# A change to a kernel

A Trainium2 kernel in raw Bass. Each change is traced through the code before it is run; then its result is given, and at the end why.

## The inputs

From the reference program:

~~~python
D_MODEL = 1024
BATCH = 1
SEQ = 512
DEPTH = 2
RG_WIDTH = D_MODEL // 2
RG_BLOCKS = 8
RG_BLOCK = RG_WIDTH // RG_BLOCKS
CONV_WIDTH = 4
RG_C = 8.0
GLA_HEADS = 4
GLA_VDIM = D_MODEL // 2
GLA_KDIM = GLA_VDIM // 2
GLA_HK = GLA_KDIM // GLA_HEADS
GLA_HV = GLA_VDIM // GLA_HEADS
GLA_LOWRANK = 16
GLA_GATE_TAU = 16.0
GLA_CHUNK = 64
EVEN_IN = 2 * RG_WIDTH + 2 * GLA_KDIM + 2 * GLA_VDIM + GLA_LOWRANK
MIX_WIDTH = RG_WIDTH + GLA_VDIM
FOX_HEADS = 16
FOX_HD = D_MODEL // FOX_HEADS
FOX_BLOCK = 128
ODD_IN = 4 * D_MODEL + FOX_HEADS
D_FF = 4 * D_MODEL
N_EVEN = (DEPTH + 1) // 2
N_ODD = DEPTH // 2
ALPHA = (2 * DEPTH) ** 0.25
BETA = (8 * DEPTH) ** -0.25
LN_EPS = 1e-5
RMS_EPS = 1e-6
HEAD_DIM = 64
ATTN_SCALE = HEAD_DIM ** -0.5
ROPE_THETA = 10000.0
Q_BLOCK = 128
NEG_INF = -1e30
NORM_EPS = 1e-6
A_HEADS = D_MODEL // (4 * HEAD_DIM)
A_KV_HEADS = max(1, A_HEADS // 2)
A_WINDOW = 128
B_HEADS = D_MODEL // (4 * HEAD_DIM)
B_KV_HEADS = 1
CMP_STRIDE = 16
SLC_LEN = 64
def setup_inputs(seed=0):
    out = dict(first_inputs(seed))
    for name, value in second_inputs(seed + 1).items():
        if name != "x":
            out[name + "_2"] = value
    return out
def setup_inputs(seed=0):
    import zlib
    import numpy as np
    out = dict(_drawn_inputs(seed))
    spreads = {}
    factors = {'ev_conv_b': 3.51,
     'ev_rg_ba': 54.325,
     'ev_rg_bx': 37.568,
     'ev_gla_w_up': 3.088,
     'ev_gla_b_up': 8.0,
     'ev_gla_norm_g': 6.621,
     'od_b_f': 37.488,
     'od_q_norm_g': 8.0,
     'od_k_norm_g': 8.0,
     'mlp_b1': 3.945,
     'mlp_b2': 2.772,
     'ada_b_2': 3.769,
     'attn_sinks_2': 8.0,
     'cmp_k_w1_2': 4.316,
     'cmp_k_w2_2': 4.387,
     'cmp_pe_k_2': 8.0,
     'cmp_pe_v_2': 8.0,
     'gdn_norm_2': 2.7}
    for name, (base, spread) in spreads.items():
        noise = np.random.default_rng([zlib.crc32(name.encode()), seed]).standard_normal(out[name].shape)
        drawn = base * np.exp(spread * noise) if base else spread * noise
        out[name] = jnp.asarray(drawn.astype(out[name].dtype))
    for name, factor in factors.items():
        out[name] = (out[name] * factor).astype(out[name].dtype)
    return out
~~~

## The kernel

This version passes the check below. Parts that the changes do not touch are left out, as marked.

~~~python
import collections
import numpy as np
import concourse.bass as bass
from concourse import mybir
from concourse.alu_op_type import AluOpType as ALU
P = 128
D = 1024
T = 512
KT = D // P
NTB = T // P
RING = 4
NSPLIT = 3
# ... lines 13 to 17 left out
NEG = -1e30
# ... lines 19 to 33 left out
class Columns:
    def __init__(self, items):
        self.at, self.n = {}, 0
        for name, width in items:
# ... lines 38 to 45 stand in the diff
                ("fox_bf", 1), ("fox_qg", 1), ("fox_kg", 1), ("mlp_b1", 64), ("mlp_b2", 16), ("c2", 8),
                ("final", 8)])
VEC2 = Columns([("norm_mix", 8), ("norm_ffn", 8), ("conv_w", 48), ("gdn_norm", 1), ("sinks", 4),
                ("A_log", 4), ("dt_bias", 4), ("pe_k", 16), ("pe_v", 16)])
def constants():
    out = np.zeros((P, CONST.n), np.float32)
    def put(name, a, rows=P):
        c, w = CONST.at[name]
        out[:rows, c:c + w] = np.asarray(a, np.float32).reshape(rows, w)
    r, c = np.arange(P)[:, None], np.arange(P)[None, :]
    same = r // 64 == c // 64
    put("ident", r == c)
    put("ones", np.ones((P, P)))
    put("mean", np.full((P, P), 1.0 / D))
    put("one64", same)
    put("mean64", same / 64.0)
    put("tri", same & (r <= c))
    rot = np.zeros((P, P))
    for h in (0, 64):
        for d in range(32):
            rot[h + 32 + d, h + d] = -1.0
            rot[h + d, h + 32 + d] = 1.0
# ... lines 68 to 76 stand in the diff
    put("chunk_reset", np.broadcast_to(t % 64 != 0, (P, T)))
    inv = (1.0 / (10000.0 ** (np.arange(0, 64, 2, dtype=np.float32) / 64))).astype(np.float32)
    ang = (t.astype(np.float32)[None, :] * inv[:, None]).astype(np.float32)
    put("cos", np.tile(np.cos(ang), (4, 1)))
    put("sin", np.tile(np.sin(ang), (4, 1)))
    ends = np.arange(N_CMP) * 16 + 31
    valid = ends[None, None, :] <= (np.arange(NTB)[None, :, None] * P + np.arange(P)[:, None, None])
    put("cmp_add", np.where(valid, 0.0, NEG))
# ... lines 85 to 87 left out
def causal_rows():
    out = np.zeros((P, T), np.float32)
    out[:, T - P:] = np.where(np.arange(P)[None, :] <= np.arange(P)[:, None], 0.0, NEG)
# ... lines 91 to 100 left out
def panels_of(w):
    k, n = w.shape
    pk, pn = -k % D, -n % P
# ... lines 104 to 117 left out
    def put(w, *keys):
        panels = panels_of(np.asarray(w))
        per = len(panels) // len(keys)
        assert per * len(keys) == len(panels), keys
        for n, key in enumerate(keys):
            data[key] = list(panels[n * per:(n + 1) * per])
# ... lines 124 to 131 left out
        for half in range(2):
# ... lines 133 to 156 left out
    for half in range(2):
# ... lines 158 to 189 left out
    two = lambda g: np.concatenate([g, g])[:, None]
# ... lines 191 to 216 left out
        for half in range(2):
# ... lines 218 to 246 left out
class Ledger:
# ... lines 248 to 254 left out
    def step(self, name, by=1):
        sem = self.sem(name)
        self.value[name] += by
        return sem, by
    def mark(self, name, *event, by=1):
        sem = self.sem(name)
        self.value[name] += by
        self.also(name, *event)
        return sem, by
    def also(self, name, *event):
        assert event not in self.made, event
        self.made[event] = (name, self.value[name])
    def last(self, name):
        return self.sem(name), self.value[name]
    def at(self, *event):
        if not self.table:
            return self.sem("unknown"), 1
        name, value = self.table[event]
        return self.sem(name), value
def build(nc, io, table):
    ev = Ledger(nc, table)
    at, mark, step, last = ev.at, ev.mark, ev.step, ev.last
# ... lines 277 to 287 left out
    U = sb("work", [P, KT, T])
    UHI = sb_alias("in_high", nc.sbuf_base, [P, KT, T], F32R)
    ULO = sb("in_low", [P, KT, T], F32R)
    U2 = sb_alias("work_2", nc.sbuf_base, [P, KT, T], F32)
    M = sb("mixer_out", [P, KT, T])
    H = sb("hidden", [P, 32, T])
# ... lines 294 to 305 left out
    COL = sb("columns", [P, 256])
# ... lines 307 to 309 left out
    def const(name, rows=P):
        c, w = CONST.at[name]
        return C[0:rows, c:c + w]
# ... lines 313 to 318 left out
    ident, ones = const("ident"), const("ones")
    EPS = {1e-5: const("eps")[:, 0:1], 1e-6: const("eps")[:, 1:2]}
    R = TMP[:, 0, 0:T]
    LNG, LNS, RB = (COL[:, 88 + 8 * z:96 + 8 * z] for z in range(3))
# ... lines 323 to 329 stand in the diff
    u_split = lambda k: (UHI[:, k, :], ULO[:, k, :])
    h_split = lambda k: (HSPLIT[:, 0, k, :], HSPLIT[:, 1, k, :])
    STAGE = 16
# ... lines 333 to 335 left out
    split_panels = [n for n, key in enumerate(KEYS) if key[0] not in WHOLE]
    split_turn = {n: i for i, n in enumerate(split_panels)}
    ada_panels = {key[1]: n for n, key in enumerate(KEYS) if key[0] == "ada"}
# ... lines 339 to 367 left out
    tok = wide(AV, 3).rearrange("p (b c) -> p b c", b=NTB)
# ... lines 369 to 371 left out
    ngc, brow, crow = gc, gl, lnq
    c4 = lambda ap: ap.rearrange("p (b h) -> p b h", b=NTB)
    xw = lambda ap: ap.rearrange("p (j n) -> p j n", j=16)
    hid = PT[:, 1, 0:4 * 32].rearrange("p (w m n) -> p w m n", w=2, m=2)
# ... lines 376 to 382 stand in the diff
    glast = COL[:, 32:64]
    ulo = lambda n: U2[:, n, :]
    gw = lambda e, n: ulo(n) if e == 0 else U[:, n, :]
    ga = lambda h: (B[0], B[6])[h % 2]
    gb_ = lambda h: (B[1], B[7])[h % 2]
    def split_tile(l, ahead_, h):
        z = (hyb_turn(l) + ahead_) % NSPLIT
# ... lines 390 to 396 stand in the diff
    v_new = (heads(5), heads(7))
    decay = glast.rearrange("p (h c) -> p h c", h=GH)
    def fox_items():
        items = []
        for hp in range(KT):
            q, k_ = (fox_tile(hp, z) for z in (0, 1))
            for b in reversed(range(NTB)):
                w_ = (b + 1) * P
                for e in range(2):
                    hr = slice(64 * e, 64 * e + 64)
# ... lines 407 to 410 left out
    def hyb_items():
        items = []
        add, mul, c0 = const("cmp_add"), const("cmp_mul"), CONST.at["band"][0]
        for hp in range(2):
            for b in range(NTB):
# ... lines 416 to 424 left out
        for hp in range(2):
            for b in range(NTB):
# ... lines 427 to 429 left out
                causal = const("chunk_reset")[:, T - w_:T]
                halves = [(slice(64 * e, 64 * e + 64), B[5][64 * e:64 * e + 64, b * P:w_]) for e in range(2)]
                for hr, out in halves:
                    items.append(dict(q=H[hr, BQ + hp, b * P:w_], k=kcmp[hr, :], width=N_CMP, gates=gates(0), out=out,
                                      mask=add[:, cols], valid=mul[:, cols], v=[vcmp], start=True, stop=False))
                for hr, out in halves:
                    items.append(dict(q=H[hr, BQR + hp, b * P:w_], k=H[hr, KS2, 0:w_], width=w_, gates=gates(1), out=out,
                                      mask=causal, v=[vsw[:, c, 0:64] for c in range(b + 1)], start=False, stop=False))
                for hr, out in halves:
                    items.append(dict(q=H[hr, BQR + hp, b * P:w_], k=H[hr, KW2, 0:w_], width=w_, gates=gates(2), out=out,
                                      mask=causal, v=[vsw[:, c, 64:128] for c in range(b + 1)], start=False, stop=True))
# ... lines 441 to 443 left out
    def delta_steps():
        out = []
        for pair in range(2):
            hs = (2 * pair, 2 * pair + 1)
            out += [(name, h) for name in ("rows", "tok", "kk") for h in hs] + [("xt", hs)]
            for k in range(1, 5):
                out += [("p", hs, k)] + [("q", h, k) for h in hs]
            out += [("p", hs, 5), ("last", hs)] + [("uw", h) for h in hs]
        for c in range(8):
            out += [("scan", c), ("kv", c)]
        return out
    HYB_SLOTS, FOX_SLOTS = 34, 34
    STEPS = {(1 + n // 2, n % 2): what for n, what in enumerate(delta_steps())}
    assert len(STEPS) <= 2 * (HYB_SLOTS - 1)
# ... lines 458 to 463 left out
    def tensor_program():
# ... lines 465 to 474 left out
        def gemm(key, x, ktiles=KT, ready=None):
            bank = gemm_bank(key)
# ... lines 477 to 545 left out
        def even():
# ... lines 547 to 579 left out
            for m in range(2):
                pe.wait_ge(*at("gla_ke", m))
                if m == 0:
                    pe.wait_ge(*at("v_out", NTB - 1))
# ... lines 584 to 632 left out
        def paired_attention(name, items, probs, turn_banks, slots, begin, fill, out_free):
            n = len(items) // 2
            for d in range(slots):
# ... lines 636 to 656 left out
                for z in range(2):
                    if z:
                        fill(d, 1)
                    if 1 <= d <= n:
                        i = 2 * d - 2 + z
                        w, bank = items[i]["width"], turn_banks[i % len(turn_banks)]
# ... lines 663 to 669 left out
        def fox():
            gemm(("fl",), u_split, ready=lambda k: ("norm_out", "ln", 1, k))
            gemm_tok(("fv", 0), 4, 2, 512, ("fv", 0), B[4:8])
            def norm(hp, z):
                bank = gemm_bank(("fnorm", hp, z))
# ... lines 675 to 695 left out
            def out_free(d):
                if d % 4 == 0:
                    if d == 0:
                        pe.wait_ge(*at("fv_out", 1, NTB - 1))
# ... lines 700 to 702 left out
        def hybrid(l):
# ... lines 704 to 746 left out
            pe.wait_ge(*at("tok_out", l, NTB - 1))
# ... lines 748 to 823 left out
            paired_attention(("hyb", l), hyb_items(), HYB_PROBS, [B[4]], HYB_SLOTS, begin, fill, out_free)
        def delta_step(l, name, *which):
            if name == "rows":
                h, = which
# ... lines 828 to 841 stand in the diff
                ins.then_inc(*mark("tensor_gdn", "gdn_tok", l, h))
            elif name == "kk":
                h, = which
# ... lines 845 to 894 stand in the diff
                o, ck, ST2, bo = 64 * (c % 2), chunk(c), state[c % 2], B[6 + c % 2]
                pe.wait_ge(*at("scan_state", l, c))
                if c == 0:
                    pe.wait_ge(*at("gdn_uw", l, 3))
                for h in range(GH):
                    ins = pe.matmul(B[0][o:o + 64, h * P:h * P + P], wt(l, h)[:, ck], ST2[:, h, :], start=True, stop=True)
# ... lines 901 to 903 left out
                for h in range(GH):
                    pe.matmul(bo[:, h * 64:h * 64 + 64], ST2[:, h, :], H[:, h, ck], start=(h == 0), stop=False,
                              skip_group_check=True)
            elif name == "kv":
                c, = which
                b, o, ck, VN, bo = c // 2, 64 * (c % 2), chunk(c), v_new[c % 2], B[6 + c % 2]
                pe.wait_ge(*at("scan_vnew", l, c))
                if c < 7:
                    for h in range(GH):
                        ins = pe.matmul(B[1][:, h * P:h * P + P], H[o:o + 64, KDEC + h, blk(b)], VN[o:o + 64, h, :],
# ... lines 914 to 920 stand in the diff
        even()
        project(lambda m: ("even_out", m), 0, lambda k: ("even_low", k))
        layer_norm(0)
# ... lines 924 to 933 left out
    def vector_program():
        prepared = 0
        def low(n):
            z = split_turn[n] % NSPLIT
            v.wait_ge(*at("high", n))
            v.tensor_tensor(WLO[:, z, :], ring[:, n % RING, :], WHI[:, z, :].bitcast(F32),
                            ALU.subtract).then_inc(*mark("weights_low", "low", n))
# ... lines 941 to 956 left out
        def softplus_neg(sem, out, x, tmp, event):
# ... lines 958 to 960 left out
            v.tensor_tensor(out, tmp, out, ALU.subtract).then_inc(*mark(sem, "softplus_neg", event))
            v.wait_ge(*last(sem))
        def conv4(sem, src, tile, wcol, bias, event):
            v.tensor_scalar(tile, src[:, 0:T], wcol(0), bias, ALU.mult,
                            ALU.add if bias is not None else ALU.bypass).then_inc(*step(sem))
# ... lines 966 to 969 left out
        def partial_sum(sem, total, tiles, m, event):
            if 1 <= m <= KT - 3:
                if ev.value.get(sem):
                    v.wait_ge(*last(sem))
                v.tensor_tensor(total, tiles(0) if m == 1 else total, tiles(m), ALU.add).then_inc(
# ... lines 975 to 979 left out
        def residual(key, i, m, event):
            prepare(ahead(key))
            v.wait_ge(*at("evicted", key))
            v.scalar_tensor_tensor(X[:, m, :], X[:, m, :], ALPHA, TMP[:, m % 2, 0:T], ALU.mult,
                                   ALU.add).then_inc(*mark("residual", *event))
        def gated(key, m, gcol_, event):
            prepare(ahead(key))
            v.wait_ge(*at("gemm", key))
            v.scalar_tensor_tensor(X[:, m, :], B_of(key)[:, :], gcol_[:, m:m + 1], X[:, m, :], ALU.mult,
                                   ALU.add).then_inc(*mark("residual", "evicted", key))
            ev.also("residual", *event)
        def layer_norm(i, gcol_, bcol, mod):
            v.wait_ge(*at("ln_mean", i, KT - 1))
            for k in range(KT):
                v.wait_ge(*at("res", i, k))
                v.tensor_tensor(X[:, k, :], X[:, k, :], B[2][:, :], ALU.subtract).then_inc(
                    *mark("vector_norm", "ln_centre", i, k))
            if mod is not None:
# ... lines 998 to 1001 left out
                v.tensor_tensor(LNS, LNS, mod[:, 0:8], ALU.add).then_inc(*mark("modulations", "ln_shift", i))
# ... lines 1003 to 1010 left out
        def norm_split(event, gain, shift):
            def tile_low(k):
                v.wait_ge(*at("norm_high", *event, k))
                v.scalar_tensor_tensor(ULO[:, k, :], H[:, STAGE + k, :], shift(k), UHI[:, k, :].bitcast(F32), ALU.add,
                                       ALU.subtract).then_inc(*mark("vector_norm", "norm_out", *event, k))
# ... lines 1016 to 1024 left out
        def input_low(k, src, high, event):
            v.wait_ge(*at(*high))
            v.tensor_tensor(ULO[:, k, :], src, UHI[:, k, :].bitcast(F32), ALU.subtract).then_inc(
                *mark("vector_norm", *event))
        def hidden_low(at_, tmp, high, event):
            v.wait_ge(*at(*high))
            v.tensor_tensor(HSPLIT[:, 1, at_, :], tmp, HSPLIT[:, 0, at_, :].bitcast(F32), ALU.subtract).then_inc(
                *mark("vector_mlp", *event))
        def mlp(l, i, mod):
            for half in range(2):
                for j in range(HALF):
# ... lines 1036 to 1039 left out
                    v.tensor_tensor(h, h, h, ALU.mult).then_inc(*mark("vector_mlp", "up_square", l, half, j))
                    hidden_low(j, h, ("up_high", l, half, j), ("up_low", l, half, j))
                if half == 0:
# ... lines 1043 to 1047 left out
                    v.tensor_tensor(gb, gb, RB, ALU.add).then_inc(*mark("modulations", "mlp_gate", l))
# ... lines 1049 to 1097 left out
                v.tensor_tensor_scan(bc, const("chunk_reset"), la, 0.0, ALU.mult, ALU.add).then_inc(
                    *mark(sem, "gla_cum", m))
# ... lines 1100 to 1158 left out
        def paired_attention(name, items, probs, turn_banks, slots, bias, fill, end):
            n, sem = len(items) // 2, "vector_attention"
            for d in range(slots):
# ... lines 1162 to 1195 left out
                if 1 <= d <= n:
                    i = 2 * d - 1
                    w, bank = items[i]["width"], turn_banks[i % len(turn_banks)]
# ... lines 1199 to 1228 left out
                v.tensor_tensor(part, part, const("causal"), ALU.add).then_inc(*step("vector_attention"))
# ... lines 1230 to 1250 left out
        def hybrid(l):
# ... lines 1252 to 1260 left out
            def rope(key, dst):
# ... lines 1262 to 1265 left out
                v.tensor_tensor(TMP[:, 1, 0:T], B[2][:, :], const("sin"), ALU.mult).then_inc(*mark(sem, "rope_sin", key))
                v.tensor_tensor(dst, rope_raw(key), const("cos"), ALU.mult).then_inc(*step(sem))
                v.wait_ge(*last(sem))
                v.tensor_tensor(dst, dst, TMP[:, 1, 0:T], ALU.add).then_inc(*mark(sem, "rope", key))
# ... lines 1270 to 1276 left out
            def windows(which, src, pos):
                x, base = H[:, XK + which, 0:16 * N_CMP], M[:, src, :]
                v.wait_ge(*at("evicted", (("kc", "vc")[which], l)))
                for jp in range(16):
                    v.tensor_scalar(x[:, jp * N_CMP:(jp + 1) * N_CMP], base[:, 2 * jp:2 * jp + 16 * (N_CMP - 1) + 1:16],
                                    vec2(pos, jp, jp + 1), None, ALU.add).then_inc(
# ... lines 1283 to 1299 left out
            for b in range(NTB):
                v.tensor_tensor(x[:, b, :], sm[:, b, 12:16], vec2("dt_bias"), ALU.add).then_inc(*step(sem))
# ... lines 1302 to 1305 left out
            for b in range(NTB):
                v.scalar_tensor_tensor(x[:, b, :], c4(gc)[:, b, :], -1.0, COL[:, 84:88], ALU.mult, ALU.mult).then_inc(
                    *(mark(sem, "gcol", l) if b == NTB - 1 else step(sem)))
# ... lines 1309 to 1329 left out
            if l == 0:
                v.wait_ge(*at("causal"))
# ... lines 1332 to 1375 left out
        def delta_columns(l, part):
            sem = "vector_gdn"
            if part == 0:
                v.wait_ge(*at("l2_ln", l))
                v.wait_ge(*at("decay_sums", l))
                v.scalar_tensor_tensor(bege, lnk, -0.5, gc, ALU.mult, ALU.add).then_inc(*step(sem))
                v.tensor_tensor(COL[:, 64:80], lnq, lnk, ALU.subtract).then_inc(*step(sem))
                v.wait_ge(*last(sem))
                v.scalar_tensor_tensor(crow, lnq, -0.5, gc, ALU.mult, ALU.add).then_inc(*step(sem))
                v.wait_ge(*last(sem))
                v.scalar_tensor_tensor(ngc, lnk, -0.5, gc, ALU.mult, ALU.subtract).then_inc(*step(sem))
                v.wait_ge(*last(sem))
                v.tensor_tensor(gle, gl, ngc, ALU.add).then_inc(*mark(sem, "gdn_exponents", l))
            else:
                v.wait_ge(*at("gdn_exp", l))
                v.tensor_tensor(bege, bege, beta, ALU.mult).then_inc(*step(sem))
                v.tensor_tensor(brow, brow, beta, ALU.mult).then_inc(*mark(sem, "gdn_cols", l))
# ... lines 1393 to 1440 stand in the diff
            elif name == "q":
# ... lines 1442 to 1454 stand in the diff
                    v.wait_ge(*at("gdn_uwt", l, 3))
                    v.memset(state[0], 0.0).then_inc(*mark(sem, "scan_state", l, 0))
            elif name == "scan":
                c, = which
                b, o, VN = c // 2, 64 * (c % 2), v_new[c % 2]
                v.wait_ge(*at("scan_w", l, c))
                v.tensor_tensor(VN[o:o + 64, :, :], H[o:o + 64, UT:UT + GH, blk(b)],
                                B[0][o:o + 64, :].rearrange("p (h e) -> p h e", h=GH), ALU.subtract).then_inc(
                                    *mark(sem, "scan_vnew", l, c))
                if c < 7:
                    v.tensor_tensor(state[(c + 1) % 2], state[c % 2], decay[:, :, c:c + 1].broadcast_to([P, GH, P]),
# ... lines 1466 to 1468 left out
            elif name == "kv":
                c, = which
                if c < 7:
                    after_c = state[(c + 1) % 2]
                    v.wait_ge(*at("scan_kv", l, c))
                    v.tensor_tensor(after_c, after_c, B[1][:, :].rearrange("p (h e) -> p h e", h=GH), ALU.add).then_inc(
# ... lines 1475 to 1479 left out
        v.tensor_scalar(scales, scales, 1.0, None, ALU.add).then_inc(*step("modulations"))
        scales = V1[:, c0 + 96:c0 + 192].rearrange("p (s x) -> p s x", x=24)[:, :, 8:16]
        v.tensor_scalar(scales, scales, 1.0, None, ALU.add).then_inc(*step("modulations"))
        v.wait_ge(*last("modulations"))
        for n in range(4):
            for k in (2 * n, 2 * n + 1):
# ... lines 1486 to 1488 left out
                v.tensor_scalar(H[:, STAGE + k, :], X[:, k, :], MODS[:, 8 + k:9 + k], MODS[:, k:k + 1], ALU.mult,
                                ALU.add).then_inc(*mark("vector_start", "u_stage", k))
# ... lines 1491 to 1511 left out
    def scalar_program():
        prepared = 0
        def high(n):
# ... lines 1515 to 1518 left out
            s.activation(WHI[:, i % NSPLIT, :], ring[:, n % RING, :], ACT.Copy).then_inc(*mark("weights_high", "high", n))
# ... lines 1520 to 1530 left out
        def evict_blocks(gemm_event, last_panel, banks, dst, width, event):
            prepare(ahead(last_panel))
            s.wait_ge(*at(*gemm_event))
            for b in range(NTB):
                s.activation(dst(b), banks[b][:, 0:width], ACT.Copy).then_inc(*mark("scalar_evict", *event, b))
        def input_high(k, src, ready, event):
            s.wait_ge(*at(*ready))
            s.activation(UHI[:, k, :], src, ACT.Copy).then_inc(*mark("scalar_norm", *event))
# ... lines 1539 to 1541 left out
        def softplus(sem, x, tmp, event):
            s.activation(tmp, x, ACT.Abs).then_inc(*step(sem))
            s.wait_ge(*last(sem))
            s.activation(tmp, tmp, ACT.Exp, scale=-1.0).then_inc(*step(sem))
            s.wait_ge(*last(sem))
            s.activation(tmp, tmp, ACT.Ln, bias=1.0).then_inc(*mark(sem, "softplus", event))
        def inv_sqrt(sem, bank, eps, out, event, scale=1.0, key=None):
            s.activation(out, bank[:, :], ACT.Ln, bias=EPS[eps], scale=scale).then_inc(
                *(step(sem) if key is None else mark(sem, "evicted", key)))
            s.wait_ge(*last(sem))
            s.activation(out, out, ACT.Exp, scale=-0.5).then_inc(*mark(sem, *event))
        def residual(key, m, gcol_, bias, before):
# ... lines 1554 to 1558 left out
            if bias is None:
                s.activation(tmp, B_of(key)[:, :], ACT.Copy, scale=gcol_[:, m:m + 1]).then_inc(
# ... lines 1561 to 1697 left out
        def paired_attention(name, items, probs, turn_banks, slots, fill, end):
            n, sem = len(items) // 2, "scalar_attention"
            for d in range(slots):
# ... lines 1701 to 1712 left out
                if 1 <= d <= n:
                    i = 2 * d - 2
                    w, bank = items[i]["width"], turn_banks[i % len(turn_banks)]
# ... lines 1716 to 1772 left out
        def hybrid(l):
# ... lines 1774 to 1794 left out
                s.activation(H[:, m, :], H[:, m, :], ACT.Silu).then_inc(*mark(sem, "conv_done", l, m))
# ... lines 1796 to 1821 left out
            for name, dst in (("kc", KC), ("vc", VC)):
# ... lines 1823 to 1825 left out
                s.activation(M[0:64, dst, :], B_of(key)[0:64, :], ACT.Copy).then_inc(*step("scalar_evict"))
                s.wait_ge(*at("cmp_edge", name, l))
                s.activation(M[64:P, dst, 0:T - 1], B_of(key)[64:P, 1:T], ACT.Copy).then_inc(
# ... lines 1829 to 1831 left out
            s.wait_ge(*at("tok_out", l, NTB - 1))
            for src, dst, event in ((sm[:, :, 16:20], c4(beta), "hyb_gates"), (sm[:, :, 0:12], sm[:, :, 32:44], "nsa_gates")):
                s.activation(dst, src, ACT.Exp, scale=-1.0).then_inc(*step(sem))
# ... lines 1835 to 1837 left out
                s.activation(dst, dst, ACT.Exp, scale=-1.0).then_inc(*mark(sem, event, l))
            s.wait_ge(*at("gcol_neg", l))
            softplus(sem, gcol, gl, ("gcol", l))
            s.activation(COL[:, 84:88], vec2("A_log"), ACT.Exp).then_inc(*mark(sem, "a_exp", l))
# ... lines 1842 to 1874 left out
            s.activation(H[0:64, CMP, 0:N_CMP], B[2][0:64, 0:N_CMP], ACT.Copy).then_inc(*step(sem))
            s.activation(H[64:P, CMP, 0:N_CMP], B[4][64:P, 0:N_CMP], ACT.Copy).then_inc(*step(sem))
            s.activation(vcmp, B[3][0:N_CMP, 0:64], ACT.Copy).then_inc(*mark(sem, "cmp_done", l))
# ... lines 1878 to 1881 left out
            s.activation(lnq, B[6][:, 0:16], ACT.Ln, bias=const("eps")[:, 2:3], scale=float(P)).then_inc(*step(sem))
# ... lines 1883 to 1920 left out
        def attention_and_delta(l):
            def fill(d, part):
                if (d, part) == (0, 0):
                    s.wait_ge(*at("gdn_exponents", l))
                    s.activation(glast, B[7][:, 32:64], ACT.Exp).then_inc(*step("scalar_gdn"))
                    s.activation(brow, COL[:, 64:80], ACT.Exp, scale=0.5).then_inc(*step("scalar_gdn"))
                    s.activation(gle, gle, ACT.Exp).then_inc(*step("scalar_gdn"))
                    s.activation(bege, bege, ACT.Exp).then_inc(*mark("scalar_gdn", "gdn_exp", l))
                if (d, part) in STEPS:
                    delta_step(l, *STEPS[d, part])
            def end(d):
                if d in HYB_ENDS:
                    t = HYB_ENDS[d]
                    s.wait_ge(*at("hyb", l, "product", d))
                    s.activation(M[:, t, :], B[5][:, :], ACT.Copy).then_inc(*mark("scalar_hybrid", "hyb_mix", l, t))
            paired_attention(("hyb", l), hyb_items(), HYB_PROBS, [B[4]], HYB_SLOTS, fill, end)
        def delta_step(l, name, *which):
            sem = "scalar_gdn"
# ... lines 1939 to 1947 stand in the diff
                s.wait_ge(*at("gdn_tok", l, h))
                for dst, bank, scale in ((gw(e, VBT), gb_(h), beta), (H[:, KDEC + h, :], ga(h), gle)):
                    if scale is gle:
                        s.wait_ge(*at("gdn_kbg", l, h))
                    for b in range(NTB):
# ... lines 1953 to 1966 stand in the diff
                s.activation(H[:, UT + h, :], ga(h)[:, :], ACT.Copy).then_inc(*step(sem))
                s.activation(wt(l, h), gb_(h)[:, :], ACT.Copy).then_inc(*mark(sem, "gdn_uw", l, h))
            elif name == "scan":
                c, = which
                if 1 <= c <= 3:
                    input_high(c - 1, M[:, c - 1, :], ("hyb_mix", l, c - 1), ("hyb_high", l, c - 1))
            elif name == "kv":
                c, = which
                s.wait_ge(*at("scan_o", l, c))
                s.activation(M[:, 4:8, chunk(c)], B[6 + c % 2][:, 0:256].rearrange("p (h t) -> p h t", h=GH),
                             ACT.Copy).then_inc(*mark(sem, "scan_out", l, c))
# ... lines 1978 to 2018 left out
    def gpsimd_program():
# ... lines 2020 to 2022 left out
        for hd in range(FOX_H):
            if hd >= 4:
                g.wait_ge(*at("fox", "max", 8 * ((hd - 4) // 2) + 6 + hd % 2))
            g.dma_start(fox_bias(hd), io["forget"][hd:hd + 1, :].broadcast_to([P, T])).then_inc(
# ... lines 2027 to 2078 left out
~~~

## The check

Each version is built for the chip and then run in the instruction-level simulator with its race detector on. The run must end, and the outputs must be finite and agree with the reference within bounds. A version can fail by a data race, a semaphore race, a deadlock, NaN or inf, wrong values, a read of memory that it has not written, or a refusal by the build. The simulator fills memory that was never written with NaN and refuses most reads of bytes that still belong to an earlier tile. The race detector takes semaphore waits and drains, with what follows from them, as order. Queue order serves between TensorE's matmuls and transposes, except in the row-tile case below; on another engine it does not order a compute instruction's write after an earlier compute instruction's read, whatever the distance. It also counts as data races, when nothing orders them, two engines on one PSUM bank and 32-partition quadrant, reads included; two matmuls from different row tiles of one tiling mode into one bank and quadrant; and two Pool instructions in which different Q7 cores both read or both write the same 16 partitions, the cores being counted from each operand's start partition. A wait on an engine's compute instruction covers its earlier compute instructions. Most reads of SBUF or PSUM bytes last written under another tensor's name are refused, padding included.

## Change 1, to the kernel above

~~~diff
--- before.py
+++ after.py
@@ -38,8 +38,8 @@
             self.at[name] = (self.n, width)
             self.n += width
 CONST = Columns([("ident", 128), ("ones", 128), ("mean", 128), ("one64", 128), ("mean64", 128), ("tri", 128),
-                 ("rot", 128), ("band", 128), ("causal", 128), ("decay_mask", 128), ("strict", 128),
-                 ("levels", 6 * 128), ("gla_mask", 64), ("chunk_reset", T), ("cos", T), ("sin", T),
+                 ("rot", 128), ("band", 128), ("causal", 128), ("decay_mask", 64), ("ident64", 64),
+                 ("levels", 6 * 64), ("gla_mask", 64), ("chunk_reset", T), ("cos", T), ("sin", T),
                  ("cmp_add", NTB * N_CMP), ("cmp_mul", NTB * N_CMP), ("eps", 3)])
 VEC1 = Columns([("c", 8), ("ada_b", N_ADA), ("ln_g", 32), ("ln_b", 32), ("conv_w", 16), ("conv_b", 4),
                 ("rg_ba", 4), ("rg_bx", 4), ("rg_lam", 4), ("gla_b", 2), ("gla_g", 4), ("gla_up", 256),
@@ -68,9 +68,10 @@
     put("rot", rot)
     put("causal", np.where(c <= r, 0.0, NEG))
     put("band", np.where(c > r, 0.0, NEG))
-    put("decay_mask", np.where(same & (r <= c), 0.0, NEG))
-    put("strict", same & (r < c))
-    put("levels", np.stack([((c >> k) & 1 == 1) & ((r >> k) & 1 == 0) & (r >> (k + 1) == c >> (k + 1))
+    i, j = np.arange(P)[:, None] % 64, np.arange(64)[None, :]
+    put("decay_mask", np.where(i <= j, 0.0, NEG))
+    put("ident64", i == j)
+    put("levels", np.stack([((j >> k) & 1 == 1) & ((i >> k) & 1 == 0) & (i >> (k + 1) == j >> (k + 1))
                             for k in range(6)], 1))
     put("gla_mask", np.tile(np.triu(np.ones((64, 64))), (2, 1)))
     t = np.arange(T)
@@ -323,7 +324,9 @@
     blk = lambda b: slice(b * P, b * P + P)
     chunk = lambda c: slice(c * 64, c * 64 + 64)
     r4 = lambda ap: ap.rearrange("p (b c) -> p b c", b=NTB)
-    over = lambda ap: ap.rearrange("p (a c) -> p a c", a=1).broadcast_to([P, NTB, P])
+    over = lambda ap: ap.rearrange("p (a c) -> p a c", a=1).broadcast_to([P, 2 * NTB, 64])
+    r8 = lambda ap: ap.rearrange("p (n c) -> p n c", n=2 * NTB)
+    half = lambda z: slice(64 * z, 64 * z + 64)
     wide = lambda a, n=4: H[:, a:a + n, :].rearrange("p a t -> p (a t)")
     u = lambda k: U[:, k, :]
     mix = lambda k: M[:, k, :]
@@ -376,7 +379,7 @@
     kcmp, vcmp = H[:, CMP, 0:N_CMP], H[0:N_CMP, CMP, 64:128]
     GM, GF = COL[:, 96:104], COL[:, 104:112]
     UT, KDEC = 4, 8
-    KBT, ATL, XM, XTM, PM, KBG, VBT, EG = range(8)
+    PMB, ATL, XM, XTM, PM, KBG, VBT, EG = range(8)
     CMPM = M[:, 0:4, :].rearrange("p (n h) t -> p n (h t)", h=2)
     CMPW = CMPM.rearrange("p n (k c) -> p n k c", k=KT)
     CMPW2 = PT[:, 0, 0:2 * P].rearrange("p (m c) -> p m c", m=2)
@@ -390,7 +393,11 @@
         return (W2HI if h < 2 else W2LO)[:, z, (h % 2) * T:(h % 2) * T + T]
     qk = lambda l, h: split_tile(l, 1, h)
     wt = lambda l, h: split_tile(l, 2, h)
-    level_mask = lambda e, k: M[:, 4 + 2 * e + k % 2, :]
+    pk = lambda e, n: U2[:, n, 256 * e:256 * e + 256]
+    pkb = lambda e, n, z, b: U2[half(z), n, 256 * e + 64 * b:256 * e + 64 * b + 64]
+    level_pair = lambda k: M[:, 4 + k % 2, :]
+    level_block = lambda e, k, z, b: M[half(z), 4 + k % 2, 256 * e + 64 * b:256 * e + 64 * b + 64]
+    out64 = lambda bank, z, b: bank[half(z), 64 * b:64 * b + 64]
     lev = const("levels")
     heads = lambda n: ulo(n).rearrange("p (h e) -> p h e", h=GH)
     state = (heads(4), heads(6))
@@ -828,14 +835,17 @@
                 pe.wait_ge(*(at("gdn_cols", l) if h < 2 else at("gdn_uw", l, h - 2)))
                 for b in range(NTB):
                     pe.matmul(ga(h)[:, blk(b)], c4(crow)[:, b, h:h + 1].broadcast_to([P, P]), ident, start=True, stop=True)
-                    ins = pe.matmul(gb_(h)[:, blk(b)], c4(brow)[:, b, h:h + 1].broadcast_to([P, P]), ident,
-                                    start=True, stop=True)
+                for n, x in enumerate((brow, crow)):
+                    for b in range(NTB):
+                        for z in range(2):
+                            ins = pe.matmul(out64(gb_(h), z, NTB * n + b), c4(x)[:, b, h:h + 1].broadcast_to([P, 64]),
+                                            ident[:, half(z)], start=True, stop=True)
                 ins.then_inc(*mark("tensor_gdn", "gdn_rows", l, h))
             elif name == "tok":
                 h, = which
                 pe.wait_ge(*at("conv_done", l, 8 + h))
                 pe.wait_ge(*at("gdn_eg", l, h))
-                pe.wait_ge(*at("gdn_kbt", l, h))
+                pe.wait_ge(*at("gdn_pmb", l, h))
                 for bank, src in ((ga(h), 4 + h), (gb_(h), 8 + h)):
                     for b in range(NTB):
                         ins = pe.transpose(bank[:, blk(b)], H[:, src, blk(b)], ident)
@@ -845,50 +855,67 @@
                 e = h % 2
                 pe.wait_ge(*at("gdn_kbg", l, h))
                 pe.wait_ge(*at("gdn_kdec", l, h))
-                for b in range(NTB):
-                    pe.matmul(ga(h)[:, blk(b)], H[:, 4 + h, blk(b)], gw(e, KBT)[:, blk(b)], start=True, stop=True)
-                    ins = pe.matmul(gb_(h)[:, blk(b)], H[:, 4 + h, blk(b)], H[:, h, blk(b)], start=True, stop=True)
+                for bank, src in ((ga(h), 4 + h), (gb_(h), h)):
+                    for b in range(NTB):
+                        for z in range(2):
+                            ins = pe.matmul(out64(bank, z, b), H[:, 4 + h, chunk(2 * b + z)], H[:, src, chunk(2 * b + z)],
+                                            start=True, stop=True)
                 ins.then_inc(*mark("tensor_gdn", "gdn_kk", l, h))
             elif name == "xt":
-                for e, h in enumerate(which[0]):
+                for h in which[0]:
                     pe.wait_ge(*at("gdn_xtm", l, h))
+                for turn_ in range(2):
                     for b in range(NTB):
-                        ins = pe.transpose(ga(h)[:, blk(b)], gw(e, XTM)[:, blk(b)], ident)
-                    ins.then_inc(*mark("tensor_gdn", "gdn_xt", l, h))
+                        for e, h in enumerate(which[0]):
+                            z = turn_ ^ e
+                            ins = pe.matmul(out64(ga(h), z, b), pkb(e, XTM, z, b), const("ident64")[half(z), :],
+                                            start=True, stop=True)
+                ins.then_inc(*mark("tensor_gdn", "gdn_xt", l, which[0]))
             elif name == "p":
                 hs, k = which
-                for e, h in enumerate(hs):
-                    pe.wait_ge(*at("gdn_mask", l, h, k))
+                pe.wait_ge(*at("gdn_mask", l, hs, k))
+                for h in hs:
                     pe.wait_ge(*at("gdn_xm", l, h, k))
                     if k > 1:
                         pe.wait_ge(*at("gdn_xtm_k", l, h, k - 1))
+                for turn_ in range(2):
                     for b in range(NTB):
-                        ins = pe.matmul(gb_(h)[:, blk(b)], level_mask(e, k)[:, blk(b)], gw(e, XM)[:, blk(b)],
-                                        start=True, stop=True)
-                    ins.then_inc(*mark("tensor_gdn", "gdn_p", l, h, k))
+                        for e, h in enumerate(hs):
+                            z = turn_ ^ e
+                            ins = pe.matmul(out64(gb_(h), z, b), level_block(e, k, z, b), pkb(e, XM, z, b),
+                                            start=True, stop=True)
+                ins.then_inc(*mark("tensor_gdn", "gdn_p", l, hs, k))
             elif name == "q":
                 h, k = which
                 e = h % 2
                 pe.wait_ge(*at("gdn_pc", l, h, k))
-                for b in range(NTB):
-                    ins = pe.matmul(ga(h)[:, blk(b)], gw(e, XTM)[:, blk(b)], gw(e, PM)[:, blk(b)], start=True, stop=True)
+                for turn_ in range(2):
+                    for b in range(NTB):
+                        z = turn_
+                        pe.matmul(out64(ga(h), z, b), pkb(e, XTM, z, b), pkb(e, PM, z, b), start=True, stop=True)
+                        z = 1 - turn_
+                        ins = pe.matmul(out64(gb_(h), z, b), pkb(e, PM, z, b), pkb(e, XTM, z, b), start=True, stop=True)
                 ins.then_inc(*mark("tensor_gdn", "gdn_q", l, h, k))
-                for b in range(NTB):
-                    ins = pe.matmul(gb_(h)[:, blk(b)], gw(e, PM)[:, blk(b)], gw(e, XTM)[:, blk(b)], start=True, stop=True)
-                ins.then_inc(*mark("tensor_gdn", "gdn_qt", l, h, k))
             elif name == "last":
-                for e, h in enumerate(which[0]):
+                for h in which[0]:
                     pe.wait_ge(*at("gdn_pc", l, h, 5))
+                for turn_ in range(2):
                     for b in range(NTB):
-                        ins = pe.matmul(gb_(h)[:, blk(b)], gw(e, PM)[:, blk(b)], gw(e, XTM)[:, blk(b)], start=True, stop=True)
-                    ins.then_inc(*mark("tensor_gdn", "gdn_qt", l, h, 5))
+                        for e, h in enumerate(which[0]):
+                            z = turn_ ^ e
+                            ins = pe.matmul(out64(gb_(h), z, b), pkb(e, PM, z, b), pkb(e, XTM, z, b), start=True, stop=True)
+                ins.then_inc(*mark("tensor_gdn", "gdn_last", l, which[0]))
             elif name == "uw":
                 h, = which
                 e = h % 2
                 pe.wait_ge(*at("gdn_xtm_k", l, h, 5))
-                for b in range(NTB):
-                    pe.matmul(ga(h)[:, blk(b)], gw(e, XTM)[:, blk(b)], gw(e, VBT)[:, blk(b)], start=True, stop=True)
-                    ins = pe.matmul(gb_(h)[:, blk(b)], gw(e, KBG)[:, blk(b)], gw(e, XTM)[:, blk(b)], start=True, stop=True)
+                for turn_ in range(2):
+                    for b in range(NTB):
+                        z = turn_
+                        pe.matmul(ga(h)[half(z), blk(b)], pkb(e, XTM, z, b), gw(e, VBT)[half(z), blk(b)], start=True, stop=True)
+                        z = 1 - turn_
+                        ins = pe.matmul(gb_(h)[:, chunk(2 * b + z)], gw(e, KBG)[half(z), blk(b)], pkb(e, XTM, z, b),
+                                        start=True, stop=True)
                 ins.then_inc(*mark("tensor_gdn", "gdn_uwt", l, h))
             elif name == "scan":
                 c, = which
@@ -914,7 +941,7 @@
                                         start=True, stop=True)
                     ins.then_inc(*mark("tensor_gdn", "scan_kv", l, c))
                 for h in range(GH):
-                    ins = pe.matmul(bo[:, h * 64:h * 64 + 64], VN[o:o + 64, h, :], qk(l, h)[o:o + 64, ck], start=False,
+                    ins = pe.matmul(bo[:, h * 64:h * 64 + 64], VN[o:o + 64, h, :], qk(l, h)[o:o + 64, 64 * b:64 * b + 64], start=False,
                                     stop=True, skip_group_check=True)
                 ins.then_inc(*mark("tensor_gdn", "scan_o", l, c))
         pe.wait_ge(*at("loads"))
@@ -1393,48 +1420,54 @@
         def delta_step(l, name, *which):
             sem = "vector_gdn"
             col = lambda a, h: c4(a)[:, :, h:h + 1].broadcast_to([P, NTB, P])
-            def level(e, h, k):
-                v.tensor_tensor(r4(level_mask(e, k)), r4(gw(e, ATL)), over(lev[:, k * P:(k + 1) * P]), ALU.mult).then_inc(
-                    *mark(sem, "gdn_mask", l, h, k))
+            def level(hs, k):
+                v.tensor_tensor(r8(level_pair(k)), r8(U2[:, ATL, :]), over(lev[:, k * 64:(k + 1) * 64]), ALU.mult).then_inc(
+                    *mark(sem, "gdn_mask", l, hs, k))
             def inner(e, h):
-                v.tensor_tensor(qk(l, h), gb_(h)[:, :], gw(e, PM), ALU.mult).then_inc(*step(sem))
+                v.tensor_tensor(qk(l, h)[:, 0:256], gb_(h)[:, 0:256], pk(e, PM), ALU.mult).then_inc(*step(sem))
+            def with_beta(e, h):
+                v.wait_ge(*at("gdn_pm", l, h))
+                v.tensor_tensor(pk(e, PMB), pk(e, PM), gb_(h)[:, 0:256], ALU.mult).then_inc(*mark(sem, "gdn_pmb", l, h))
             if name == "rows":
                 h, = which
                 e = h % 2
                 v.wait_ge(*at("gdn_rows", l, h))
                 for b in range(NTB):
-                    v.scalar_tensor_tensor(gw(e, PM)[:, blk(b)], ga(h)[:, blk(b)], c4(ngc)[:, b, h:h + 1],
-                                           const("decay_mask"), ALU.add, ALU.add).then_inc(
+                    v.scalar_tensor_tensor(pk(e, PM)[:, 64 * b:64 * b + 64], gb_(h)[:, 256 + 64 * b:320 + 64 * b],
+                                           c4(ngc)[:, b, h:h + 1], const("decay_mask"), ALU.add, ALU.add).then_inc(
                                                *(mark(sem, "gdn_decay", l, h) if b == NTB - 1 else step(sem)))
-                v.wait_ge(*at("conv_done", l, 4 + h))
-                v.tensor_tensor(gw(e, KBT), H[:, 4 + h, :], gb_(h)[:, :], ALU.mult).then_inc(*mark(sem, "gdn_kbt", l, h))
+                if e == 1:
+                    with_beta(0, h - 1)
             elif name == "tok":
                 h, = which
                 e = h % 2
+                if e == 0:
+                    with_beta(1, h + 1)
                 v.wait_ge(*at("gdn_tok", l, h))
                 v.tensor_tensor(r4(gw(e, KBG)), r4(ga(h)[:, :]), col(bege, h), ALU.mult).then_inc(*mark(sem, "gdn_kbg", l, h))
             elif name == "kk":
                 h, = which
                 e = h % 2
                 v.wait_ge(*at("gdn_kk", l, h))
-                v.tensor_tensor(gw(e, ATL), ga(h)[:, :], gw(e, PM), ALU.mult).then_inc(*step(sem))
-                v.wait_ge(*last(sem))
-                v.tensor_tensor(r4(gw(e, XM)), r4(gw(e, ATL)), over(lev[:, 0:P]), ALU.mult).then_inc(*step(sem))
-                v.wait_ge(*last(sem))
-                v.tensor_tensor(r4(gw(e, XTM)), over(ident), r4(gw(e, XM)), ALU.subtract).then_inc(
-                    *mark(sem, "gdn_xtm", l, h))
+                v.tensor_tensor(pk(e, ATL), ga(h)[:, 0:256], pk(e, PMB), ALU.mult).then_inc(*step(sem))
                 if e == 0:
                     inner(e, h)
+                else:
+                    v.wait_ge(*last(sem))
+                    v.tensor_tensor(r8(U2[:, XM, :]), r8(U2[:, ATL, :]), over(lev[:, 0:64]), ALU.mult).then_inc(*step(sem))
+                    v.wait_ge(*last(sem))
+                    v.tensor_tensor(r8(U2[:, XTM, :]), over(const("ident64")), r8(U2[:, XM, :]), ALU.subtract).then_inc(
+                        *mark(sem, "gdn_xtm", l, h))
+                    ev.also(sem, "gdn_xtm", l, h - 1)
+                    inner(e, h)
             elif name == "xt":
-                inner(1, which[0][1])
-                for e, h in enumerate(which[0]):
-                    level(e, h, 1)
+                level(which[0], 1)
             elif name == "p":
                 hs, k = which
-                for e, h in enumerate(hs):
-                    if k < 5:
-                        v.wait_ge(*at("gdn_p", l, h, k))
-                        level(e, h, k + 1)
+                if k < 5:
+                    if k > 1:
+                        v.wait_ge(*at("gdn_p", l, hs, k - 1))
+                    level(hs, k + 1)
                 if k == 1:
                     for e, h in enumerate(hs):
                         v.tensor_tensor(H[:, h, :], H[:, h, :], gw(e, EG), ALU.mult).then_inc(*step(sem))
@@ -1442,13 +1475,13 @@
                 h, k = which
                 e = h % 2
                 v.wait_ge(*at("gdn_q", l, h, k))
-                v.tensor_tensor(gw(e, XM), gw(e, XM), ga(h)[:, :], ALU.subtract).then_inc(*mark(sem, "gdn_xm", l, h, k + 1))
-                v.wait_ge(*at("gdn_qt", l, h, k))
-                v.tensor_tensor(gw(e, XTM), gw(e, XTM), gb_(h)[:, :], ALU.subtract).then_inc(*mark(sem, "gdn_xtm_k", l, h, k))
+                v.tensor_tensor(pk(e, XM), pk(e, XM), ga(h)[:, 0:256], ALU.subtract).then_inc(*mark(sem, "gdn_xm", l, h, k + 1))
+                v.tensor_tensor(pk(e, XTM), pk(e, XTM), gb_(h)[:, 0:256], ALU.subtract).then_inc(
+                    *mark(sem, "gdn_xtm_k", l, h, k))
             elif name == "last":
+                v.wait_ge(*at("gdn_last", l, which[0]))
                 for e, h in enumerate(which[0]):
-                    v.wait_ge(*at("gdn_qt", l, h, 5))
-                    v.tensor_tensor(gw(e, XTM), gw(e, XTM), gb_(h)[:, :], ALU.subtract).then_inc(
+                    v.tensor_tensor(pk(e, XTM), pk(e, XTM), gb_(h)[:, 0:256], ALU.subtract).then_inc(
                         *mark(sem, "gdn_xtm_k", l, h, 5))
             elif name == "uw":
                 if which[0] == 3:
@@ -1939,9 +1972,10 @@
             if name == "rows":
                 h, = which
                 e = h % 2
+                s.wait_ge(*at("gdn_rows", l, h))
+                s.activation(gw(e, EG), ga(h)[:, :], ACT.Exp).then_inc(*mark(sem, "gdn_eg", l, h))
                 s.wait_ge(*at("gdn_decay", l, h))
-                s.activation(gw(e, EG), ga(h)[:, :], ACT.Exp).then_inc(*mark(sem, "gdn_eg", l, h))
-                s.activation(gw(e, PM), gw(e, PM), ACT.Exp).then_inc(*step(sem))
+                s.activation(pk(e, PM), pk(e, PM), ACT.Exp).then_inc(*mark(sem, "gdn_pm", l, h))
             elif name == "tok":
                 h, = which
                 e = h % 2
@@ -1953,14 +1987,14 @@
                         ins = s.activation(dst[:, blk(b)], bank[:, blk(b)], ACT.Copy, scale=c4(scale)[:, b, h:h + 1])
                         ins.then_inc(*(mark(sem, "gdn_kdec", l, h) if scale is gle and b == NTB - 1 else step(sem)))
             elif name == "xt":
+                s.wait_ge(*at("gdn_xt", l, which[0]))
                 for e, h in enumerate(which[0]):
-                    s.wait_ge(*at("gdn_xt", l, h))
-                    s.activation(gw(e, XM), ga(h)[:, :], ACT.Copy).then_inc(*mark(sem, "gdn_xm", l, h, 1))
+                    s.activation(pk(e, XM), ga(h)[:, 0:256], ACT.Copy).then_inc(*mark(sem, "gdn_xm", l, h, 1))
             elif name == "p":
                 hs, k = which
+                s.wait_ge(*at("gdn_p", l, hs, k))
                 for e, h in enumerate(hs):
-                    s.wait_ge(*at("gdn_p", l, h, k))
-                    s.activation(gw(e, PM), gb_(h)[:, :], ACT.Copy).then_inc(*mark(sem, "gdn_pc", l, h, k))
+                    s.activation(pk(e, PM), gb_(h)[:, 0:256], ACT.Copy).then_inc(*mark(sem, "gdn_pc", l, h, k))
             elif name == "uw":
                 h, = which
                 s.wait_ge(*at("gdn_uwt", l, h))
~~~

### Trace

1. Inventory, in the diff's order.
   - Constants: `decay_mask` becomes 64 wide, `ident64` replaces `strict`, and `levels` becomes 6*64. The constant block shrinks.
   - `over` broadcasts to [P, 8, 64]; `r8` and `half` are new.
   - `KBT` becomes `PMB`. `pk`/`pkb` pack both heads of a pair into `U2[:, n]`, 256 columns each. The masks shrink to `M[:, 4 + k % 2]`.
   - TensorE: `rows`, `kk`, `xt`, `p`, `q`, `last` and `uw` become 64-wide blocks in B[0], B[1], B[6], B[7]. The `scan_o` moving operand is re-indexed.
   - VectorE and ScalarE: packed operands, `with_beta`, and events `gdn_pmb`, `gdn_pm`, `gdn_last`. `gdn_xt`, `gdn_p` and `gdn_mask` are now keyed by pair.

2. Is the layout right? In `rows`, `out64(gb_(h), z, NTB*n+b)` puts brow in columns 0:256 and crow in 256:512; n=1, b=3 ends at column 512, one full bank. Partition 64z+i holds chunk 2b+z. VectorE reads `256 + 64*b:320 + 64*b`, adds `ngc` per partition and masks with i<=j. `PMB = PM * brow` then replaces the old scaling of K by brow before the product. In `scan_o`, chunk c has b=c//2 and o=64(c%2), so `qk[o:o+64, 64*b:64*b+64]` is the packed block, within the 256 columns written. The values agree.

3. Are the `rows` and `tok` orders kept?
   - ScalarE waits `gdn_rows`, then writes EG from ga while VectorE reads gb: two banks. It waits `gdn_decay` before the in-place exp.
   - `with_beta` waits `gdn_pm`. The tensor `tok` waits `gdn_eg` (ga read) and `gdn_pmb`, which comes after both gb reads.
   - The dropped `conv_done, 4 + h` wait leaves no reader of K on VectorE there. The later `H[:, h, :]` multiply has passed `gdn_kk`, behind tensor `tok`'s `conv_done, 8 + h`.

4. Can the later `gdn_pmb` deadlock? `tok 0` at slot (2,0) needs VectorE's `rows 1` at (1,1), which needs `gdn_rows(1)` at (1,1) and `gdn_pm(0)` from (1,0). `tok 1` at (2,1) needs VectorE's (2,0), whose `with_beta(1, h + 1)` comes before its `gdn_tok` wait. Distance one half-slot already occurs in `xt` after `kk` and in `p` after `xt`. No cycle appears in the printed lines.

5. `kk` and `xt`: are full tiles read half written? `kk` uses K=128 and writes quadrants by z, so there is one row tile. Head 0 writes `pk(0, ATL)`; head 1 writes its half, waits `last(sem)`, then reads all of `U2[:, ATL, :]`. `ev.also` gives the even head the same `gdn_xtm` value. `inner(1)` reads B[7] while `xt` writes B[0] and B[6]. `p` waits `gdn_mask`, issued after `inner`, before writing B[7]. Closed.

6. Mask slots: `level(k+1)` writes M[4+(k+1)%2]. At k=1 it writes M[4], which no earlier level of the pair uses. At k=2 it writes M[5], read by p(1), and waits `gdn_p(...,1)`. At k=4 it writes M[5] after waiting p(3). For the second pair, pair 0's p products precede `rows` on TensorE. Closed by `if k > 1: v.wait_ge(...)`.

7. PM, XM and XTM reuse: ScalarE overwrites PM after `gdn_p`, itself after `gdn_mask` and so after `inner`. VectorE updates XM and XTM after `gdn_q`, whose increment follows all sixteen products. `last` waits both `gdn_pc(...,5)`. `state[0]` (U2[4]) is cleared after `gdn_uwt(3)`, past the last PM reader.

8. Row tiles in `xt`, `p`, `q` and `last`: operands lie in `half(z)`, giving K=64 and row tile 64z, with output in `bank[half(z)]`. Row tile 0 writes only quadrants 0–1 of any bank and row tile 64 only quadrants 2–3. Do two row tiles share a bank and quadrant? No, because `out64` ties the output half to z.

9. `uw`, first product: `ga(h)[half(z), blk(b)]` has the same tie, so it closes like step 8.

10. `uw`, second product: `gb_(h)[:, chunk(2 * b + z)]` from `gw(e, KBG)[half(z), blk(b)]`. Here K=64 and M=128, so the output covers all 128 partitions, every quadrant, whichever z is used. For h=0 the bank is B[1].
    - Turn 0, z=1: b=0..3 writes columns 64, 192, 320, 448 from row tile 64.
    - Turn 1, z=0: b=0..3 writes columns 0, 128, 256, 384 from row tile 0.
    Both are 64-row by 128-column products into one bank and all its quadrants. Disjoint columns do not help, since the PSUM page of the Trainium skill says to guard by bank and quadrant, and that different row tiles must not access one bank together.

11. Does something order turn 0's last gb write (z=1, b=3) before turn 1's first (z=0, b=0)? Between them stands only `pe.matmul(ga(h)[half(1), blk(0)], ...)`, a 64x64 product on row tile 64 into B[0]. No `wait_ge` lies inside the loops; the only wait is `gdn_xtm_k` before them. The check takes queue order between TensorE's matmuls and transposes except across row tiles of one tiling mode that write one bank and quadrant, which is this case. The TensorE page has matmuls starting and ending in program order, yet different row tiles overlap, so in-order ends do not separate the writes.

12. Could the intervening product separate them, being 64 columns wide where gb's is 128? The Trainium skill does not say that a change of tile shape drains the array, nor how the mode is named. This remains the one uncertainty. The old `uw` used K=128 for both and never met it.

13. Remaining places: `scan` and `kv` keep their waits, and `wt` and UT are copied after `gdn_uwt`. The name `half` is local inside `mlp`, so the lambda survives there; other scopes are left out.

14. Weighing: the values, slots and semaphores close. The fault found is step 10's pair of row tiles in B[1], first at `uw 0`, present on every schedule and repeated for each head. Unless a shape change counts as order, the forecast is a data race in PSUM.

Verdict before the run: it fails with a data race (chance of passing: 40 in 100).

### Result

The version failed with a data race.

~~~text
PsumBankConflict: PSUM bank conflict (core 0): PE WRITE(bank1) and the earlier PE WRITE(bank1) both use PSUM bank 1, partitions 0-31, and nothing orders them: the earlier instruction is PE instruction #6576 and engine PE is only synchronized with PE instructions through #6565. PSUM collision: two Tensor Engine matmuls from different row tiles (stationary operands at SBUF partitions 64 and 0, tiling mode 64x128) write the same PSUM bank quadrant (partitions 0-127 and 0-127) without ordering. The PE array runs different row tiles of one tiling mode concurrently; on trn2 this is NRT error 1004 (PSUM_COLLISION) at 4 or more fp32 columns per matmul and silently wrong sums at 1-2 columns.
Prior Instruction I-7633 :  PE Matmult out=[dt.float32@bank1_set+448:[[512, 128], [1, 64]]] in=[dt.float32@work_2_50_set+263872:[[4096, 64], [1, 64]], dt.float32@work_2_50_set+265088:[[4096, 64], [1, 128]]] start_tensor_calc=True stop_tensor_calc=True tile_size=(64, 128) tile_position=(64, 0) 
Current Instruction I-7635 :  PE Matmult out=[dt.float32@bank1_set:[[512, 128], [1, 64]]] in=[dt.float32@work_2_50_set+1536:[[4096, 64], [1, 64]], dt.float32@work_2_50_set+2560:[[4096, 64], [1, 128]]] start_tensor_calc=True stop_tensor_calc=True tile_size=(64, 128) tile_position=(0, 0) 
~~~

## Trying a fix

Trace steps 10 and 11 found this fault. In `uw`, #6576 writes bank1 from row tile 64 at `+448`, which is turn 0, z=1, b=3. I-7635 follows at column 0 from row tile 0, which is turn 1, z=0. A repair needs a completion wait between the turns.

~~~diff
--- before.py
+++ after.py
@@ -911,4 +911,7 @@
                 pe.wait_ge(*at("gdn_xtm_k", l, h, 5))
                 for turn_ in range(2):
+                    if turn_:
+                        ins.then_inc(*step("tensor_gdn"))
+                        pe.wait_ge(*last("tensor_gdn"))
                     for b in range(NTB):
                         z = turn_
~~~

Turn 0's last `gb_(h)` product now raises `tensor_gdn`, and TensorE waits for that count before turn 1, so all four row-tile-64 writes are complete. The wait needs only an issued matmul, so it adds no cycle. `xt`, `p`, `q` and `last` tie the row tile to the output half, and `kv` changes row tile behind `scan_state`. The remaining risk is a fault in the second pair, the scan or left-out lines, which the first stop hid. Chance of passing: 85 in 100.

The patched version passed the check.

The pass confirms the wait between the turns and shows no second fault in the simulator; the patched version was not run on a chip. It cures the fault, giving up overlap between the turns, even for the `ga(h)` product that shared no quadrant. "A repair needs a completion wait" is too strong: separate banks for the row tiles would serve too. For `kv`, printed lines suffice: VectorE passes `scan_kv` before its next `scan_vnew`.

## Why change 1 failed

The rule stands on the PSUM page of the Trainium skill: matmuls from different row tiles of one tiling mode may not write one bank and quadrant unordered, even at disjoint columns. Before the change both `uw` products had K=128, so there was one row tile. A chip may be exposed too: error 1004 was measured at 4 or more columns, and these products have 64. Whether the product between them delays the overlap was not run.

The trace in hindsight. The forecast was right, by the right cause; steps 10 and 11 decided it. Step 12 left open whether the 64-column product between the writes counts as order; for the checker it does not. Step 13 set aside scopes that are left out. Step 1 is too broad: in `rows` the products into `ga(h)` keep their 128-wide blocks, and the first product of `uw` still writes 128 columns; the forecast does not turn on it. The trace named no second fault. The steps that closed the packed layout, slots and waits stand in code that the patched version leaves alone, and its pass agrees with them in the simulator.

To carry over. When a matmul is cut into row tiles, as into K=64 halves here, check each output's partitions against its row tile: if two row tiles of one tiling mode write the same quadrant of a bank, look for a semaphore wait or a drain that orders them, since queue order and disjoint columns do not serve.
